# Layer-1 expert weight streaming: one down-projection block moved out of the ring into dead activation space, with down-projection operands read as two halves

A Trainium2 kernel in raw Bass, reviewed for correctness before it was run.

## The reference

~~~python
import jax, jax.numpy as jnp
from jax import lax
import numpy as np
D_MODEL = 1024
BATCH = 1
SEQ = 256
DEPTH = 2
GRID_W = 64
CTX_LEN = 256
EPS = 1e-6
GLA_HEADS = 4
GLA_DV = D_MODEL // 2 // GLA_HEADS
GLA_DK = GLA_DV // 2
GLA_RANK = 16
GLA_NORMALIZER = 16.0
GLA_CHUNK = 64
CONV_CH = D_MODEL // 2
CONV_WIDTH = 31
ATT_HEAD_DIM = 128
ATT_HEADS = D_MODEL // ATT_HEAD_DIM
ATT_KV_HEADS = max(1, ATT_HEADS // 4)
ATT_BLOCK = 128
ROPE_THETA = 10000.0
MOE_GROUPS = 4
MOE_EXPERTS_PER_GROUP = 4
MOE_EXPERTS = MOE_GROUPS * MOE_EXPERTS_PER_GROUP
MOE_TOP_K = 2
MOE_HIDDEN = D_MODEL // 2
N_EVEN = (DEPTH + 1) // 2
N_ODD = DEPTH // 2
EVEN_SPLITS = [GLA_HEADS * GLA_DK, GLA_HEADS * GLA_DK, GLA_HEADS * GLA_DV, GLA_HEADS * GLA_DV,
               GLA_RANK, GLA_RANK, CONV_CH, CONV_CH]
EVEN_IN = int(sum(EVEN_SPLITS))
EVEN_MIX = GLA_HEADS * GLA_DV + CONV_CH
ODD_IN = (ATT_HEADS + 2 * ATT_KV_HEADS) * ATT_HEAD_DIM
ODD_MIX = ATT_HEADS * ATT_HEAD_DIM
kernel_name = "hybrid_gla_conv_gqa_hmoe_dit"
def rms_norm(x):
    xf = x.astype(jnp.float32)
    return (xf * lax.rsqrt(jnp.mean(xf * xf, axis=-1, keepdims=True) + EPS)).astype(x.dtype)
def layer_norm(x, g, b):
    xf = x.astype(jnp.float32)
    mu = jnp.mean(xf, axis=-1, keepdims=True)
    var = jnp.mean(jnp.square(xf - mu), axis=-1, keepdims=True)
    return ((xf - mu) * lax.rsqrt(var + EPS)).astype(x.dtype) * g + b
def modulate(x, shift, scale):
    return rms_norm(x) * (1.0 + scale) + shift
def gla_chunked(q, k, v, log_a, s0):
    b_, h_, t_, dk = q.shape
    dv = v.shape[-1]
    n = t_ // GLA_CHUNK
    qc = q.reshape(b_, h_, n, GLA_CHUNK, dk)
    kc = k.reshape(b_, h_, n, GLA_CHUNK, dk)
    vc = v.reshape(b_, h_, n, GLA_CHUNK, dv)
    cum = jnp.cumsum(log_a.astype(jnp.float32).reshape(b_, h_, n, GLA_CHUNK, dk), axis=3)
    last = cum[:, :, :, -1:, :]
    q_t = qc * jnp.exp(cum)
    k_t = kc * jnp.exp(-cum)
    k_end = kc * jnp.exp(last - cum)
    mask = jnp.tril(jnp.ones((GLA_CHUNK, GLA_CHUNK), dtype=bool))
    att = jnp.where(mask, jnp.einsum('bhnid,bhnjd->bhnij', q_t, k_t), 0.0)
    o_intra = jnp.einsum('bhnij,bhnjv->bhniv', att, vc)
    u = jnp.einsum('bhnjd,bhnjv->bhndv', k_end, vc).astype(jnp.float32)
    chunk_decay = jnp.exp(last[:, :, :, 0, :])
    def step(s, inp):
        dec, uu = inp
        return dec[..., None] * s + uu, s
    s_final, s_prev = lax.scan(step, s0, (jnp.moveaxis(chunk_decay, 2, 0), jnp.moveaxis(u, 2, 0)))
    s_prev = jnp.moveaxis(s_prev, 0, 2)
    o_inter = jnp.einsum('bhnid,bhndv->bhniv', q_t, s_prev)
    o = (o_intra + o_inter).reshape(b_, h_, t_, dv).astype(v.dtype)
    return o, s_final
def even_mixer(h, s0_f, s0_b, w_in, dec_w_f, dec_b_f, dec_w_b, dec_b_b, gla_norm_g,
               conv_w, conv_b, conv_norm_g, conv_norm_b, w_out):
    b_, t_, _ = h.shape
    p = h @ w_in
    q, k, v, r, zf, zb, ca, cg = jnp.split(p, np.cumsum(EVEN_SPLITS)[:-1].tolist(), axis=-1)
    def heads(y, d):
        return y.reshape(b_, t_, GLA_HEADS, d).transpose(0, 2, 1, 3)
    q = heads(q, GLA_DK) * (GLA_DK ** -0.5)
    k = heads(k, GLA_DK)
    v = heads(v, GLA_DV)
    la_f = heads(jax.nn.log_sigmoid((zf @ dec_w_f + dec_b_f).astype(jnp.float32)) / GLA_NORMALIZER, GLA_DK)
    la_b = heads(jax.nn.log_sigmoid((zb @ dec_w_b + dec_b_b).astype(jnp.float32)) / GLA_NORMALIZER, GLA_DK)
    o_f, s_f = gla_chunked(q, k, v, la_f, s0_f)
    flip = lambda y: jnp.flip(y, axis=2)
    o_b, s_b = gla_chunked(flip(q), flip(k), flip(v), flip(la_b), s0_b)
    o = rms_norm(o_f + flip(o_b)) * gla_norm_g
    o = o.transpose(0, 2, 1, 3).reshape(b_, t_, GLA_HEADS * GLA_DV) * jax.nn.silu(r)
    u = ca * jax.nn.sigmoid(cg)
    u = lax.conv_general_dilated(u, conv_w, window_strides=(1,),
                                 padding=[(CONV_WIDTH // 2, CONV_WIDTH // 2)],
                                 dimension_numbers=('NWC', 'WIO', 'NWC'),
                                 feature_group_count=CONV_CH) + conv_b
    u = jax.nn.silu(layer_norm(u, conv_norm_g, conv_norm_b))
    out = jnp.concatenate([o, u.astype(o.dtype)], axis=-1) @ w_out
    return out, s_f, s_b
def axial_rope_tables(t_len):
    t = jnp.arange(t_len)
    row = (t // GRID_W).astype(jnp.float32)
    col = (t % GRID_W).astype(jnp.float32)
    pairs_per_axis = ATT_HEAD_DIM // 4
    inv = ROPE_THETA ** (-jnp.arange(pairs_per_axis, dtype=jnp.float32) / pairs_per_axis)
    ang = jnp.concatenate([row[:, None] * inv, col[:, None] * inv], axis=-1)
    return jnp.cos(ang), jnp.sin(ang)
def apply_rope(x, cos, sin):
    xf = x.astype(jnp.float32).reshape(*x.shape[:-1], -1, 2)
    x0, x1 = xf[..., 0], xf[..., 1]
    out = jnp.stack([x0 * cos - x1 * sin, x0 * sin + x1 * cos], axis=-1).reshape(x.shape)
    return out.astype(x.dtype)
def attn_project(h, w_in, q_norm_g, k_norm_g):
    b_, t_, _ = h.shape
    q, k, v = jnp.split(h @ w_in, [ATT_HEADS * ATT_HEAD_DIM, (ATT_HEADS + ATT_KV_HEADS) * ATT_HEAD_DIM], axis=-1)
    q = rms_norm(q.reshape(b_, t_, ATT_HEADS, ATT_HEAD_DIM)) * q_norm_g
    k = rms_norm(k.reshape(b_, t_, ATT_KV_HEADS, ATT_HEAD_DIM)) * k_norm_g
    v = v.reshape(b_, t_, ATT_KV_HEADS, ATT_HEAD_DIM)
    return q.transpose(0, 2, 1, 3), k.transpose(0, 2, 1, 3), v.transpose(0, 2, 1, 3)
def block_attention(q, k, v):
    b_, hq, tq, hd = q.shape
    kvh = k.shape[1]
    g = hq // kvh
    nb = tq // ATT_BLOCK
    qb = q.reshape(b_, kvh, g, nb, ATT_BLOCK, hd).transpose(3, 0, 1, 2, 4, 5)
    scale = hd ** -0.5
    def one_block(qi):
        s = jnp.einsum('bkgqd,bksd->bkgqs', qi, k).astype(jnp.float32) * scale
        p = jax.nn.softmax(s, axis=-1).astype(v.dtype)
        return jnp.einsum('bkgqs,bksd->bkgqd', p, v)
    o = lax.map(one_block, qb)
    return o.transpose(1, 0, 4, 2, 3, 5).reshape(b_, tq, hq * hd)
def odd_mixer(h_lat, h_ctx, cos, sin, w_in, q_norm_g, k_norm_g, w_out, need_ctx):
    q_c, k_c, v_c = attn_project(h_ctx, w_in, q_norm_g, k_norm_g)
    q_l, k_l, v_l = attn_project(h_lat, w_in, q_norm_g, k_norm_g)
    q_l = apply_rope(q_l, cos, sin)
    k_l = apply_rope(k_l, cos, sin)
    k_all = jnp.concatenate([k_c, k_l], axis=2)
    v_all = jnp.concatenate([v_c, v_l], axis=2)
    o_lat = block_attention(q_l, k_all, v_all) @ w_out
    o_ctx = block_attention(q_c, k_c, v_c) @ w_out if need_ctx else None
    return o_lat, o_ctx
def hier_moe(x, w_group, b_group, w_router, b_router, w_gate, w_up, w_down):
    g_logits = (x @ w_group).astype(jnp.float32) + b_group
    g_prob = jax.nn.softmax(g_logits, axis=-1)
    _, g_idx = lax.top_k(g_logits, 1)
    p_group = jnp.take_along_axis(g_prob, g_idx, axis=-1)
    e_all = jnp.einsum('nd,dge->nge', x, w_router).astype(jnp.float32) + b_router
    e_logits = jnp.einsum('ng,nge->ne', jax.nn.one_hot(g_idx[:, 0], MOE_GROUPS, dtype=jnp.float32), e_all)
    e_prob = jax.nn.softmax(e_logits, axis=-1)
    top_p, top_i = lax.top_k(e_prob, MOE_TOP_K)
    weights = p_group * top_p / jnp.sum(top_p, axis=-1, keepdims=True)
    expert_id = g_idx * MOE_EXPERTS_PER_GROUP + top_i
    combine = jnp.einsum('nk,nke->ne', weights, jax.nn.one_hot(expert_id, MOE_EXPERTS, dtype=jnp.float32))
    combine = combine.astype(x.dtype)
    y = jnp.zeros_like(x)
    for e in range(MOE_EXPERTS):
        hdn = jax.nn.silu(x @ w_gate[e]) * (x @ w_up[e])
        y = y + combine[:, e:e + 1] * (hdn @ w_down[e])
    return y
def setup_inputs(seed: int = 0) -> dict:
    key = jax.random.key(seed)
    ks = iter(jax.random.split(key, 40))
    def nrm(shape, s):
        return jax.random.normal(next(ks), shape, jnp.float32) * s
    D = D_MODEL
    return {
        "x": nrm((BATCH, SEQ, D), 1.0),
        "c": nrm((BATCH, D), 1.0),
        "ctx": nrm((BATCH, CTX_LEN, D), 1.0),
        "c_ctx": nrm((D,), 1.0),
        "ada_w": nrm((DEPTH, D, 6 * D), 0.5 * D ** -0.5),
        "ada_b": nrm((DEPTH, 6 * D), 0.02),
        "even_w_in": nrm((N_EVEN, D, EVEN_IN), D ** -0.5),
        "even_dec_w_f": nrm((N_EVEN, GLA_RANK, GLA_HEADS * GLA_DK), GLA_RANK ** -0.5),
        "even_dec_b_f": nrm((N_EVEN, GLA_HEADS * GLA_DK), 0.1),
        "even_dec_w_b": nrm((N_EVEN, GLA_RANK, GLA_HEADS * GLA_DK), GLA_RANK ** -0.5),
        "even_dec_b_b": nrm((N_EVEN, GLA_HEADS * GLA_DK), 0.1),
        "even_gla_norm_g": 1.0 + nrm((N_EVEN, GLA_DV), 0.02),
        "even_conv_w": nrm((N_EVEN, CONV_WIDTH, 1, CONV_CH), CONV_WIDTH ** -0.5),
        "even_conv_b": nrm((N_EVEN, CONV_CH), 0.02),
        "even_conv_norm_g": 1.0 + nrm((N_EVEN, CONV_CH), 0.02),
        "even_conv_norm_b": nrm((N_EVEN, CONV_CH), 0.02),
        "even_w_out": nrm((N_EVEN, EVEN_MIX, D), EVEN_MIX ** -0.5),
        "odd_w_in": nrm((N_ODD, D, ODD_IN), D ** -0.5),
        "odd_q_norm_g": 1.0 + nrm((N_ODD, ATT_HEAD_DIM), 0.02),
        "odd_k_norm_g": 1.0 + nrm((N_ODD, ATT_HEAD_DIM), 0.02),
        "odd_w_out": nrm((N_ODD, ODD_MIX, D), ODD_MIX ** -0.5),
        "moe_w_group": nrm((DEPTH, D, MOE_GROUPS), D ** -0.5),
        "moe_b_group": nrm((DEPTH, MOE_GROUPS), 0.01),
        "moe_w_router": nrm((DEPTH, D, MOE_GROUPS, MOE_EXPERTS_PER_GROUP), D ** -0.5),
        "moe_b_router": nrm((DEPTH, MOE_GROUPS, MOE_EXPERTS_PER_GROUP), 0.01),
        "moe_w_gate": nrm((DEPTH, MOE_EXPERTS, D, MOE_HIDDEN), D ** -0.5),
        "moe_w_up": nrm((DEPTH, MOE_EXPERTS, D, MOE_HIDDEN), D ** -0.5),
        "moe_w_down": nrm((DEPTH, MOE_EXPERTS, MOE_HIDDEN, D), MOE_HIDDEN ** -0.5),
        "final_norm_g": 1.0 + nrm((D,), 0.02),
    }
def reference(x, c, ctx, c_ctx, ada_w, ada_b, even_w_in, even_dec_w_f, even_dec_b_f, even_dec_w_b,
              even_dec_b_b, even_gla_norm_g, even_conv_w, even_conv_b, even_conv_norm_g, even_conv_norm_b,
              even_w_out, odd_w_in, odd_q_norm_g, odd_k_norm_g, odd_w_out, moe_w_group, moe_b_group,
              moe_w_router, moe_b_router, moe_w_gate, moe_w_up, moe_w_down, final_norm_g):
    b_, t_len, d_ = x.shape
    c_len = ctx.shape[1]
    cos, sin = axial_rope_tables(t_len)
    silu_c = jax.nn.silu(c)
    silu_cc = jax.nn.silu(c_ctx)
    for l in range(DEPTH):
        last = l == DEPTH - 1
        i = l // 2
        mod = (silu_c @ ada_w[l] + ada_b[l])[:, None, :]
        sh1, sc1, g1, sh2, sc2, g2 = jnp.split(mod, 6, axis=-1)
        cmod = silu_cc @ ada_w[l] + ada_b[l]
        csh1, csc1, cg1, csh2, csc2, cg2 = jnp.split(cmod, 6, axis=-1)
        h_lat = modulate(x, sh1, sc1)
        h_ctx = modulate(ctx, csh1, csc1)
        if l % 2 == 0:
            params = (even_w_in[i], even_dec_w_f[i], even_dec_b_f[i], even_dec_w_b[i], even_dec_b_b[i],
                      even_gla_norm_g[i], even_conv_w[i], even_conv_b[i], even_conv_norm_g[i],
                      even_conv_norm_b[i], even_w_out[i])
            s_zero = jnp.zeros((b_, GLA_HEADS, GLA_DK, GLA_DV), jnp.float32)
            o_ctx, s_f, s_b = even_mixer(h_ctx, s_zero, s_zero, *params)
            o_lat, _, _ = even_mixer(h_lat, s_f, s_b, *params)
        else:
            o_lat, o_ctx = odd_mixer(h_lat, h_ctx, cos, sin, odd_w_in[i], odd_q_norm_g[i],
                                     odd_k_norm_g[i], odd_w_out[i], not last)
        x = x + g1 * o_lat
        moe_params = (moe_w_group[l], moe_b_group[l], moe_w_router[l], moe_b_router[l],
                      moe_w_gate[l], moe_w_up[l], moe_w_down[l])
        if last:
            y = hier_moe(modulate(x, sh2, sc2).reshape(-1, d_), *moe_params)
            x = x + g2 * y.reshape(b_, t_len, d_)
        else:
            ctx = ctx + cg1 * o_ctx
            tokens = jnp.concatenate([modulate(x, sh2, sc2).reshape(-1, d_),
                                      modulate(ctx, csh2, csc2).reshape(-1, d_)], axis=0)
            y = hier_moe(tokens, *moe_params)
            n_lat = b_ * t_len
            x = x + g2 * y[:n_lat].reshape(b_, t_len, d_)
            ctx = ctx + cg2 * y[n_lat:].reshape(b_, c_len, d_)
    return rms_norm(x) * final_norm_g
_drawn_inputs = setup_inputs
def setup_inputs(seed=0):
    import zlib
    import numpy as np
    out = dict(_drawn_inputs(seed))
    spreads = {}
    factors = {'even_dec_b_f': 6.455,
     'even_dec_w_b': 2.841,
     'even_dec_b_b': 8.0,
     'even_gla_norm_g': 6.479,
     'even_conv_b': 8.0,
     'even_conv_norm_g': 8.0,
     'even_conv_norm_b': 7.544,
     'odd_q_norm_g': 22.813,
     'odd_k_norm_g': 23.188,
     'moe_b_group': 13.498,
     'moe_b_router': 29.609,
     'final_norm_g': 2.736}
    for name, (base, spread) in spreads.items():
        noise = np.random.default_rng([zlib.crc32(name.encode()), seed]).standard_normal(out[name].shape)
        drawn = base * np.exp(spread * noise) if base else spread * noise
        out[name] = __import__('jax').numpy.asarray(drawn.astype(out[name].dtype))
    for name, factor in factors.items():
        out[name] = (out[name] * factor).astype(out[name].dtype)
    return out
~~~

## The kernel before

This version passed the check below.

Parts that the change does not touch are left out, as marked.

~~~python
from contextlib import ExitStack
import numpy as np
import concourse.bass as bass
from concourse import mybir
ALU = mybir.AluOpType
ACT = mybir.ActivationFunctionType
F32 = mybir.dt.float32
I32 = mybir.dt.int32
U32 = mybir.dt.uint32
AX_X = mybir.AxisListType.X
P = 128
D = 1024
KC = D // P
NT = 4
NLAT = 2
H_GLA, DK, DV = 4, 64, 128
CHUNK = 64
NCH = NT * P // CHUNK
RANK = 16
CONV_CH, TAPS = 512, 31
HALO = TAPS // 2
SEG = 256 + 2 * HALO
NPT = CONV_CH // P
HEADS, KV, HD = 8, 2, 128
NEXP, EPG = 16, 4
HID = 512
HC = HID // P
CAP = (96, 64)
NARROW = 32
FULL = 2 * NT * P // (CAP[0] + NARROW + 1)
MAXOV = 2 * FULL + (2 * NT * P - FULL * (CAP[0] + NARROW + 1) > CAP[0])
assert MAXOV >= (2 * NLAT * P - 2) // CAP[1]
NTL = NEXP + MAXOV + 1
NE = (NEXP + 1, NEXP)
EPS = 1e-6
NO_TOKEN = 2 * NT * P
SLOTS = 6
BW = KC * 512
GRID_W = 64
C_ID, C_LO, C_UP, C_ONE, C_TRI, C_COS, C_SIN = 0, 128, 256, 384, 512, 640, 768
C_EPS, C_W4, C_E, C_TOK, C_SEL = 896, 897, 901, 917, 921
C_ADD = C_SEL + 12
C_THR = C_ADD + 3
C_SUM = C_THR + 2 * MAXOV
C_END = C_SUM + NEXP + EPG
A_Q, A_K, A_V, A_R, A_U, A_MIX = 0, 1024, 2048, 4096, 6144, 6144 + NPT * 2 * SEG
A_END = A_MIX + 4096
M_H2, M_XG, M_XT, M_HID, M_HT, M_Y, M_SM = 0, 2048, 4096, 6144, 7168, 8192, 10240
O_Q, O_KV, O_QT, O_KT, O_P, O_PT, O_O = 0, 2048, 4096, 6144, 7168, 8192, 10240
ADA_GROUPS = ((0, 0, 2, (1,)), (0, 2, 4, (4,)), (1, 0, 6, (1, 4)))
def constant_table():
    t = np.zeros((P, C_END), np.float32)
    r = np.arange(P)
    same = (r[:, None] // CHUNK) == (r[None, :] // CHUNK)
    t[:, C_ID:C_ID + P] = np.eye(P)
    t[:, C_LO:C_LO + P] = same & (r[:, None] <= r[None, :])
    t[:, C_UP:C_UP + P] = same & (r[:, None] >= r[None, :])
    t[:, C_ONE:C_ONE + P] = 1.0
    t[:, C_TRI:C_TRI + P] = r[:, None] < r[None, :]
    for i in range(NEXP + EPG):
        t[i::32, C_SUM + i] = 1.0
    for k in range(12):
        t[k::32, C_SEL + k] = 1.0
    for g, (_, a, n, scales) in enumerate(ADA_GROUPS):
        for s in scales:
            t[2 * (s - a):2 * (s - a) + 2, C_ADD + g] = 1.0
    tok = np.arange(NLAT * P)
    pairs = HD // 4
    inv = (np.float32(10000.0) ** (-np.arange(pairs, dtype=np.float32) / np.float32(pairs))).astype(np.float32)
    ang = np.concatenate([(tok // GRID_W).astype(np.float32)[:, None] * inv,
                          (tok % GRID_W).astype(np.float32)[:, None] * inv], axis=-1)
    for j in range(NLAT):
        t[:, C_COS + 64 * j:C_COS + 64 * j + 64] = np.cos(ang[j * P:(j + 1) * P])
        t[:, C_SIN + 64 * j:C_SIN + 64 * j + 64] = np.sin(ang[j * P:(j + 1) * P])
    t[:, C_EPS] = EPS
    t[:, C_W4:C_W4 + 4] = [4, 3, 2, 1]
    t[:, C_E:C_E + NEXP] = np.arange(NEXP)
    t[:, C_TOK:C_TOK + NT] = r[:, None] + P * np.arange(NT)[None, :] - NO_TOKEN
    for l in range(2):
        t[:, C_THR + MAXOV * l:C_THR + MAXOV * (l + 1)] = CAP[l] * np.arange(1, MAXOV + 1)
        if l == 0:
            t[:, C_THR + 1:C_THR + MAXOV] -= CAP[0] - NARROW
    return t
BESIDE = (("u", 0, 2), ("g", 1, 2), ("u", 1, 2))
def moe_blocks(l):
    out = [("g", l, 0), ("u", l, 0)]
    for e in range(1, NE[l]):
        out += [("g", l, e), ("u", l, e), ("d", l, e - 1)] if e < NEXP else [("g", l, e), ("d", l, e - 1), ("u", l, e)]
    return out + [("d", l, NE[l] - 1)]
def weight_stream():
    def ada(l, *n):
        return [("ada", l, k) for k in n]
    def ein(k):
        return [("ein", 0, k)]
    first = ada(0, 0, 2) + ein("cg") + ada(0, 1, 3)
    freed = ada(0, 0, 2, 1, 3) + ein("cg") + ada(0, *range(4, 12)) + ein("ca") + ada(1, 0, 1, 2) + ein("qk") + ada(1, 3, 4, 5, 6) + ein("v")
    freed += ada(1, *range(7, 12)) + ein("r")
    loaded = first + ein("ca") + ada(0, 4, 5, 6) + ada(0, *range(7, 12)) + ein("qk") + ada(1, 0, 1, 2, 3) + ein("v")
    loaded += ada(1, 4, 5, 6, 7) + ein("r") + ada(1, *range(8, 12))
    assert sorted(freed) == sorted(loaded)
    tail = [("eout", 0, 0), ("eout", 0, 1)] + moe_blocks(0)
    tail += [("oin", 0, 2), ("oin", 0, 0), ("oin", 0, 1), ("oout", 0, 0), ("oout", 0, 1)] + moe_blocks(1)
    return freed + tail, loaded + tail, len(freed)
def ring_places(freed, loaded, front):
    at = {b: k for k, b in enumerate(freed)}
    freed, loaded = ([b for b in blocks if b not in BESIDE] for blocks in (freed, loaded))
    slot, need = {}, {}
    for k, b in enumerate(loaded):
        slot[b] = k if k < SLOTS else slot[freed[k - SLOTS]]
        need[b] = 0 if k < SLOTS else at[freed[k - SLOTS]] + 1
    name = {slot[loaded[k]]: k % SLOTS for k in range(front, front + SLOTS)}
    nth, count = {}, [0] * SLOTS
    for b in loaded:
        slot[b] = name[slot[b]]
        count[slot[b]] += 1
        nth[b] = count[slot[b]]
    for n, b in enumerate(BESIDE):
        slot[b], nth[b], need[b] = SLOTS + n, sum(c[1] <= b[1] for c in BESIDE), 0
    after = range(len(freed), len(freed) + 3)
    order = sorted(at, key=at.get)
    return [slot[b] for b in order] + [k % SLOTS for k in after], [nth[b] for b in order], [need[b] for b in order]
def hybrid_dit(nc, A, out):
    stream, loads, front = weight_stream()
    SLOT, NTH, NEED = ring_places(stream, loads, front)
    at = {b: i for i, b in enumerate(stream)}
    ctx = ExitStack()
    with ctx:
        def sb(name, shape, dt=F32):
            return ctx.enter_context(nc.sbuf_tensor(name, shape, dt))
        sems = {}
        def sem(name):
            if name not in sems:
                sems[name] = ctx.enter_context(nc.semaphore(name))
            return sems[name]
        ring = sb("ring", [P, SLOTS, BW])
        xh = sb("xh", [P, 8 * D])
        gm = sb("gm", [P, 6 * D])
        ar = sb("ar", [P, A_END])
# ... lines 139 to 145 left out
        ps = ctx.enter_context(nc.psum_tensor("ps", [P, 8, 512], F32))
        h2_rows = nc.dram_tensor("h2_rows", (NT * P, D), F32, kind="Internal").ap()
        y_rows = nc.dram_tensor("y_rows", ((NEXP + MAXOV) * CAP[0], D), F32, kind="Internal").ap()
        x = xh[:, 0:4 * D].rearrange("p (j n) -> p j n", j=NT)
        hT = xh[:, 4 * D:8 * D].rearrange("p (c n) -> p c n", c=KC)
        hT_tail = xh[:, 6 * D:8 * D].rearrange("p (c n) -> p c n", c=KC)
        gb = gm[:, 0:4 * D].rearrange("p (k n) -> p k n", k=4)
        mla = gm[:, 4 * D:6 * D]
        beside = (xh[:, 4 * D:8 * D], xh[:, 2 * D:6 * D], gm[:, 2 * D:6 * D])
        ident = cst[:, C_ID:C_ID + P]
        ones = cst[:, C_ONE:C_ONE + P]
# ... lines 157 to 180 left out
        lastS, dec = view(A_U + 2048, 4, NCH), view(A_U + 2048 + 4 * NCH, 4, NCH)
        hflat, gflat = xh[:, 4 * D:8 * D], gm[:, 0:4 * D]
        def scratch(pt, o):
            return (gflat, hflat)[pt][:, 1024 * o:1024 * (o + 1)].rearrange("p (d n) -> p d n", d=2)
# ... lines 185 to 188 left out
        h2s, xg, xgT = view(M_H2, 2, D), view(M_XG, 2, D), view(M_XT, 2, KC, P)
        hid, hidT, yb = view(M_HID, 2, HID), view(M_HT, 2, HC, P), view(M_Y, 2, D)
        yg = [hflat[:, 0:2048].rearrange("p (k n) -> p k n", k=2), modrow, view(M_XT, 2, D), view(M_HID, 2, D)]
        last_mix = view(M_H2, 512)
# ... lines 193 to 206 left out
        R = {k: small(NT * n) for k, n in dict(
            gm=1, ge=4, gx=4, gs=1, pg=1, eq=4, sc=4, mx=1, ohg=4, el=4, m1=1, oh1=4, e2=4, m2=1,
            oh2=4, dd=1, ex=1, dn=1, rd=1, M12=32, MM=20, t12=32, lower=32,
            ek=2, r12=2, kk=2, ke=2, sl=2, ne=2, xk=2, tile=2, py=2, pb=2, tmp=16).items()}
        nov, inc, inc2 = (small(NEXP) for _ in range(3))
        cmp_c, cmp_t, ov_t = small(NEXP * MAXOV), small(2 * NT * MAXOV), small(17 * MAXOV)
        tile_hot = small(2 * NT * NTL)
        slot_hot = view(M_Y, 2 * NT, P)
        last_hot = small(NT * NARROW).rearrange("p (j n) -> p j n", j=NT)
        last_w, not_now = small(2 * NT), small(2 * NT)
        logitsT = view(M_Y + 2 * NT * P, 512)
        w1, w2 = sm[:, 0:4], sm[:, 4:8]
        key_rows, key_diag = view(M_H2, 8, P), view(M_H2 + 8 * P, 8, P)
        half = 2 * NLAT * NTL
        assert half + NTL + 9 <= 2 * NT * NTL
        slot_col, key_cols = tile_hot[:, half:half + NTL], tile_hot[:, half + NTL:half + NTL + 8]
        slot_of = tile_hot[:, half + NTL + 8:half + NTL + 9]
        mixw = hid[:, :, 256:512]
        pick = hidT[:, 0, 2, :].rearrange("p (j n) -> p j n", j=NLAT)
        count_row, place = hidT[:, 0, 3, 0:CAP[0]], hidT[:, 1, 3, 0:2 * NT]
        first_hot = view(M_HID, 2, NT * CAP[0])
        key_hit = yb[:, :, 512:1024]
        posy, posy_early = sm[:, 16:24].bitcast(I32), sm[:, 8:16].bitcast(I32)
        EARLY = NEXP - 2
        idx = sm[:, 24:24 + NTL].bitcast(I32)
        idxc = sm[:, 24 + NTL:26 + NTL].bitcast(I32)
        ov_n = sm[0:1, 26 + NTL:27 + NTL].bitcast(I32)
        ov_e = small(MAXOV)[0:1, :].bitcast(I32)
        assert 27 + NTL <= 60 and MAXOV <= NEXP
        block = ctx.enter_context(nc.Block())
        def arrival(i):
            return sem(f"block_in{min(SLOT[i], SLOTS)}")
        def arrived(eng, i):
            eng.wait_ge(arrival(i), 16 * NTH[i])
        def flat(i):
            return ring[:, SLOT[i], :] if SLOT[i] < SLOTS else beside[SLOT[i] - SLOTS]
        def blk(i):
            return flat(i).rearrange("p (c n) -> p c n", c=KC)
        UNITS = [("cg", n) for n in range(4)] + [("ca", n) for n in range(3)] + [("z", 0), ("ca", 3)]
        UNITS += [("qk", n) for n in range(4)] + [("v", n) for n in range(4)]
        UNITS += [("r", 0), ("t", 0), ("s", 0), ("r", 1), ("t", 1), ("s", 1), ("r", 2), ("r", 3)]
        Z_PARTS = 3
        def unit_bank(u):
            return u if UNITS[u][0] == "cg" else u % 2
        EB = (0, NE[0])
        XGB = ((0, 0), (NE[0] - NE[0] // 2, NE[0] // 2))
        LAST = NEXP
        ATT_BANK, KET_BANK, O_BANK = ((0, 1, 2, 3), (4, 5, 6, 7)), ((4, 5), (1, 3)), ((0, 2), (4, 6))
        KV_BANK = (((4, 5), (1, 3)), ((1, 3), (5, 7)))
        OUNITS = [("kv", 0), ("kv", 1), ("kv", 2), ("q0", 0), ("kv", 3), ("q0", 1), ("q1", 0), ("q1", 1)]
        N_SMALL = 8 + 2 * Z_PARTS
        SEQ = ([4, 5, 6, 7, 0, 1, 2, 3], [7, 6, 5, 4, 3, 2, 1, 0])
        def taken_by(u):
            return "dve" if UNITS[u] in [("ca", n) for n in range(4)] + [("s", 0)] else "act"
        def taken_count(u):
            eng = taken_by(u)
            return eng, sum(1 for v in range(u + 1) if taken_by(v) == eng)
        def wait_proj(eng, u):
            kind, n = UNITS[u]
            if kind == "s":
                eng.wait_ge(sem("cn_sum"), n + 1)
            elif n == 3:
                eng.wait_ge(sem("block_used"), at["ein", 0, kind] + 1)
            else:
                eng.wait_ge(sem("proj"), sum(1 for k, v in UNITS[:u + 1] if v != 3 and k != "s"))
        def oproj_last(u):
            return all(kind != OUNITS[u][0] for kind, _ in OUNITS[u + 1:])
        def wait_oproj(eng, u):
            if oproj_last(u):
                eng.wait_ge(sem("block_used"), at["oin", 0, {"kv": 2, "q0": 0, "q1": 1}[OUNITS[u][0]]] + 1)
# ... lines 277 to 294 left out
        OV_XGT, OV_GU, OV_SILU, OV_HID, OV_HIDT, OV_D, OV_Y, OV_MIX = range(1, 9)
        OV_STEPS = (OV_Y, OV_MIX)
        OV_PLACE = (at["d", 0, LAST], at["d", 1, NEXP - 1] + 1)
# ... lines 298 to 303 left out
        Y_BANK, LAST_Y_BANK = 3, 2
        IDX_BANK = (0, 3)
# ... lines 306 to 322 left out
        GATE_BANK = {(0, 2): (0, 2), (0, 5): (5, 7), (1, 2): (5, 6), (1, 5): (7, 1)}
        FIRST_IDX_BANK = (0, 4)
# ... lines 325 to 329 left out
        MOD_AT = {(0, 0): (0, 4, 0), (0, 1): (KC * 4, 8, 2), (1, 0): (KC * 12, 12, 0), (1, 1): (KC * 12, 12, 6)}
# ... lines 331 to 336 left out
        ADA_BANK = (6, 2, 2)
# ... lines 338 to 346 left out
        NORM = {(0, 0): (0, NT), (0, 1): (1, NT), (1, 0): (2, NT), (1, 1): (3, NLAT)}
        MS = {0: 1, 1: 2, 2: 2 + NT, 3: 5 + 2 * NT}
        MS_HEADS = 2 + 2 * NT
        MS_END = 5 + 2 * NT + NLAT
        SQBASE = {0: 0, 1: NT, 2: 2 * NT, 3: 3 * NT}
        NBASE = {1: 0, 2: NT, 3: 2 * NT}
        @block.sync
        def _(sp):
            def src(b):
# ... lines 356 to 362 left out
                    w = A["even_w_out" if kind == "eout" else "odd_w_out"]
                    return w[0, :, n * 512:(n + 1) * 512].rearrange("(c p) n -> p c n", c=KC)
                if kind == "oin":
                    return A["odd_w_in"][0, :, n * 512:(n + 1) * 512].rearrange("(p c) n -> p c n", c=KC)
                raise ValueError(kind)
            def expert_src(kind, l, e):
                if kind == "d":
                    return A["moe_w_down"][l, e, :, :].rearrange("(p c) n -> p (c n)", c=HC)
                return A["moe_w_gate" if kind == "g" else "moe_w_up"][l, e, :, :].rearrange(
                    "(p c) n -> p (c n)", c=KC)
            def load(i, s, wide=None):
                if NEED[i]:
                    sp.wait_ge(sem("block_used"), NEED[i])
                sp.dma_start(blk(i) if wide is None else wide, s).then_inc(arrival(i), 16)
            sp.dma_start(c_cols[:, 0, :], A["c"].rearrange("a (p c) -> p (a c)", c=KC)).then_inc(sem("c_in"), 16)
            sp.dma_start(c_cols[:, 1, :], A["c_ctx"].rearrange("(p c) -> p c", c=KC)).then_inc(sem("c_in"), 16)
            sp.dma_start(cst[:, :], A["consts"]).then_inc(sem("consts_in"), 16)
            def moe_stream(l):
                def expert_load(kind, e, to=None):
                    to = e if to is None else to
                    load(at[kind, l, to], expert_src(kind, l, e), wide=flat(at[kind, l, to]))
                for kind, e in [("g", 0), ("u", 0), ("g", 1), ("u", 1)]:
                    expert_load(kind, e)
                if l == 1:
                    sp.wait_ge(sem("block_used"), at["oin", 0, 1] + 1)
                    expert_load("g", 2)
                    sp.wait_ge(sem("q_rot"), 3)
                    expert_load("u", 2)
                expert_load("d", 0)
                if l == 0:
                    expert_load("g", 2)
                    sp.wait_ge(sem("h2_ps"), NT)
                    expert_load("u", 2)
                for kind, e in [("d", 1), ("g", 3), ("u", 3), ("d", 2), ("g", 4), ("u", 4)]:
                    expert_load(kind, e)
                if l == 1:
                    expert_load("d", 3)
                turn = [("d", 3), ("g", 5), ("u", 5), ("d", 4), ("g", 6), ("u", 6)]
                with sp.Fori(0, NEXP // 2 - 3) as t:
                    for kind, e in turn if l == 0 else turn[1:] + [("d", 5)]:
                        i = at[kind, l, e]
                        sp.wait_ge(sem("block_used"), NEED[i] + SLOTS * t)
                        sp.dma_start(flat(i), expert_src(kind, l, 2 * t + e)).then_inc(arrival(i), 16)
                if l == 0:
                    sp.wait_ge(sem("routed"), 1)
                    extra = sp.value_load(ov_e[:, 0:1], min_val=0, max_val=NEXP - 1)
                    for kind, e in [("d", NEXP - 3), ("g", NEXP - 1), ("u", NEXP - 1), ("d", NEXP - 2)]:
                        expert_load(kind, e)
                    expert_load("g", extra, LAST)
                    expert_load("d", NEXP - 1)
                    expert_load("u", extra, LAST)
                    overflow_stream(0)
                    expert_load("d", extra, LAST)
                else:
                    for kind, e in [("g", NEXP - 1), ("u", NEXP - 1), ("d", NEXP - 2)]:
                        expert_load(kind, e)
                    i = at["d", 1, NEXP - 1]
                    sp.wait_ge(sem("block_used"), NEED[i])
                    for h, done in enumerate((arrival(at["u", 1, 2]), arrival(i))):
                        sp.dma_start(flat(i)[:, 2 * D * h:2 * D * h + 2 * D],
                                     expert_src("d", 1, NEXP - 1)[:, 2 * D * h:2 * D * h + 2 * D]).then_inc(done, 16)
            def overflow_stream(l):
                i0 = OV_PLACE[l]
                first = 1 - l
                sp.wait_ge(sem("routed"), l + 1)
                n = sp.value_load(ov_n, min_val=0, max_val=MAXOV)
                with sp.If(n > first):
                    with sp.Fori(first, n) as t:
                        e = sp.value_load(ov_e[:, bass.ds(t, 1)], min_val=0, max_val=NEXP - 1)
                        for k, kind in enumerate("gud"):
                            sp.wait_ge(sem("block_used"), i0 + k - SLOTS + 1)
                            sp.dma_start(flat(i0 + k), expert_src(kind, l, e))\
                              .then_inc(sem(f"ov_weights{l}"), 16)
                        sp.wait_ge(sem(f"ov_step{l}"), OV_STEPS[l] * (t - first) + OV_D)
                        sp.sem_inc(sem("waits_passed"), 1)
            for b in loads[:front]:
                load(at[b], src(b))
            for b in stream[front:at[("g", 0, 0)]]:
                load(at[b], src(b))
            moe_stream(0)
            for b in stream[at[("d", 0, LAST)] + 1:at[("g", 1, 0)]]:
                if b == ("oin", 0, 2):
                    for p in range(2):
                        sp.wait_ge(sem(f"y_stored{p}"), 256)
                if b == ("oout", 0, 0):
                    sp.wait_ge(sem(f"yg_in{NT - 1}"), 32)
                load(at[b], src(b))
            moe_stream(1)
            overflow_stream(1)
            sp.wait_ge(sem("out_stored"), 16 * NLAT)
        @block.tensor
        def _(pe):
# ... lines 455 to 777 left out
            def rows_and_router(l):
# ... lines 779 to 818 left out
                M = R["MM"]
                end = 256 + 16 * (n + 1)
                for d in range(n + 1):
                    m = nc.tensor.matmul(ps[:, 1, 256 + 16 * d:end], cst[:, C_TRI:C_TRI + P] if d == 0 else ones,
                                         M[:, 0:16 * (n + 1 - d)], start=d == 0, stop=d == n, skip_group_check=True)
                m.then_inc(sem("ranks"), 1)
                if l == 1:
                    pe.wait_ge(sem("h2_act"), NT + NLAT)
# ... lines 827 to 862 left out
                for c in range(KC):
                    for q in range(4):
                        m = mm(ps[32 * q:32 * q + 32, int(up), 0:P], xgT[:, p, c, 0:NARROW],
                               w[:, c, q * P:(q + 1) * P], c == 0, c == KC - 1)
                return m
            def narrow_down(p, w):
                for c in range(HC):
                    for q in range(4):
                        m = mm(ps[32 * q:32 * q + 32, 5, 0:256], hidT[:, p, c, 0:NARROW],
                               w[:, c, 256 * q:256 * q + 256], c == 0, c == HC - 1)
                return m
            def do_down(l, p, w):
                if l == 0:
                    def tokens(g, c):
                        return hidT[:, p, c, 32 * g:32 * g + 32]
                    for c in range(HC):
                        for g in range(3):
                            mm(ps[32 * g:32 * g + 32, 5, :], tokens(g, c), w[:, c, 0:512], c == 0, c == HC - 1)
                        for g in range(2):
                            nc.tensor.matmul(ps[96:128, 5, 256 * g:256 * g + 256], tokens(g, c), w[:, c, 768:D],
                                             start=c == 0 and g == 0, stop=c == HC - 1 and g == 1,
                                             skip_group_check=True)
                    for c in range(HC):
                        for g in range(3):
                            mm(ps[32 * g:32 * g + 32, 6, 0:256], tokens(g, c), w[:, c, 512:768], c == 0, c == HC - 1)
                        m = mm(ps[96:128, 6, 0:256], tokens(2, c), w[:, c, 768:D], c == 0, c == HC - 1)
                    return m
                down_half(p, w, 0, Y_BANK)
                return down_half(p, w, 1, Y_BANK)
            def down_half(p, w, k, bank):
                for c in (2 * k, 2 * k + 1):
                    for h in range(2):
                        m = mm(ps[64 * h:64 * h + 64, bank, :], hidT[:, p, c % 2, 64 * (c // 2):64 * (c // 2) + 64],
                               w[:, c, h * 512:(h + 1) * 512], c == 0, c == HC - 1)
                return m
            def last_down():
                i, beside_u = at["d", 1, NEXP - 1], at["u", 1, 2]
                w = flat(i).rearrange("p (c n) -> p c n", c=HC)
                pe.wait_ge(sem("hidT_ready"), EB[1] + NEXP)
                pe.wait_ge(arrival(beside_u), 16 * NTH[beside_u] + 16)
                down_half(1, w, 0, LAST_Y_BANK)
                pe.wait_ge(arrival(i), 16 * NTH[i])
                down_half(1, w, 1, LAST_Y_BANK).then_inc(sem("block_used"), 1)
            def first_picked():
                pe.wait_ge(sem("picked"), 3)
                for c in range(KC):
                    for j in range(NLAT):
                        m = mm(ps[:, 2, CAP[1] * c:CAP[1] * (c + 1)], h2s[:, j, c * P:(c + 1) * P], pick[:, j, :],
                               j == 0, j == NLAT - 1)
                m.then_inc(sem("xgT_ps"), 1)
            def first_xt():
                pe.wait_ge(sem("xg_in0"), 16)
                for c in range(KC):
                    m = nc.tensor.transpose(ps[:, 3 + c // 4, (c % 4) * CAP[0]:(c % 4 + 1) * CAP[0]],
                                            xg[0:CAP[0], 0, c * P:(c + 1) * P], ident[0:CAP[0], 0:CAP[0]])
                m.then_inc(sem("xgT_ps"), 1)
            def gate_up(l, e, p, i, t, up):
                pe.wait_ge(arrival(i), 16 * NTH[i] + 16 * t)
                if not up:
                    if isinstance(e, int) and e == 0:
                        pe.wait_ge(sem("xgT_act"), l + 1)
                    if l == 0 or not (isinstance(e, int) and e == 0):
                        pe.wait_ge(sem("xgT_dve"), EB[l] + e + 1 - l)
                if not (isinstance(e, int) and e == 0 and l == 0):
                    pe.wait_ge(sem("hid_ready" if up else "silu_done"), EB[l] + e)
                if narrow(l, e):
                    narrow_product(p, up, blk(i)).then_inc(sem("block_used"), 1)
                else:
                    do_product(l, p, up, blk(i)).then_inc(sem("block_used"), 1)
            def down(l, e, p, i, t):
                pe.wait_ge(arrival(i), 16 * NTH[i] + 16 * t)
                pe.wait_ge(sem("hidT_ready"), EB[l] + e + 1)
                if not (isinstance(e, int) and e == 0):
                    if l == 0:
                        pe.wait_ge(sem("y_act"), e)
                    pe.wait_ge(sem("y_dve"), EB[l] + e)
                wd = flat(i).rearrange("p (c n) -> p c n", c=HC)
                if narrow(l, e):
                    narrow_down(p, wd).then_inc(sem("block_used"), 1)
                else:
                    do_down(l, p, wd).then_inc(sem("block_used"), 1)
            def do_mix(p):
                for j in range(NLAT):
                    for h in range(2):
                        m = nc.tensor.matmul(acc(j, h), mixw[64 * h:64 * h + 64, p, j * P:(j + 1) * P],
                                             yb[64 * h:64 * h + 64, p, 0:512], start=False, stop=True, skip_group_check=True)
                return m
            def mix_in(e, p):
                pe.wait_ge(sem("y_dve"), EB[1] + e + 1)
                do_mix(p).then_inc(sem("mixed"), 1)
            def key_spread():
                pe.wait_ge(sem("mix_src"), 2)
                pe.wait_ge(sem("hid_ready"), EB[1] + 1)
                mm(ps[:, 1, :], ones, key_diag[:, 0:4, :].rearrange("p a b -> p (a b)"))
                mm(ps[:, 3, :], ones, key_diag[:, 4:8, :].rearrange("p a b -> p (a b)")).then_inc(sem("mix_src_ps"), 1)
            def last_turned():
                pe.wait_ge(sem("mix_src"), 1)
                for j in range(NT):
                    for q in range(4):
                        m = mm(ps[32 * q:32 * q + 32, 7, j * P:(j + 1) * P], last_hot[:, j, :], ident)
                m.then_inc(sem("mix_src_ps"), 1)
            def mix_rows(j):
                if j == 0:
                    pe.wait_ge(sem("y_dve"), NE[0])
                if j >= 2:
                    pe.wait_ge(sem("mix_taken"), j - 1)
                b, cols = 4 + 2 * (j % 2), slice(j * P, (j + 1) * P)
                for half in range(2):
                    if half:
                        pe.wait_ge(sem("mixed"), 2 * j + 1)
# ... lines 973 to 1002 left out
                    step(2 * t + 5, 1, at["g", l, 5], t)
                step(NEXP - 2, 0, at["g", l, NEXP - 2], 0)
                n = pe.value_load(ov_n, min_val=0, max_val=MAXOV)
                step(NEXP - 1, 1, at["g", l, NEXP - 1], 0)
                if l == 0:
                    gate_up(0, LAST, 0, at["g", 0, LAST], 0, False)
                    down(0, NEXP - 1, 1, at["d", 0, NEXP - 1], 0)
                    gate_up(0, LAST, 0, at["u", 0, LAST], 0, True)
                    overflow(0, n)
                if l == 0:
                    down(0, LAST, 0, at["d", 0, LAST], 0)
                else:
                    last_down()
                    mix_in(NEXP - 2, 0)
                    mix_in(NEXP - 1, 1)
                    overflow(1, n)
            def overflow(l, n):
                i0, b = OV_PLACE[l], 1 - l
                first = 1 - l
                if l == 1:
                    pe.wait_ge(sem("mixed"), 2 * NT + NEXP)
                with pe.If(n > first):
                    if l == 0:
                        pe.wait_ge(sem("hid_ready"), NE[0])
                        pe.wait_ge(sem("y_act"), NEXP)
                        pe.wait_ge(sem("y_dve"), NEXP)
                    with pe.Fori(first, n) as k:
                        t = k - first
                        pe.wait_ge(sem(f"ov_step{l}"), OV_STEPS[l] * t + OV_XGT)
                        pe.wait_ge(sem(f"ov_weights{l}"), 48 * t + 48)
                        do_product(l, b, False, blk(i0))
                        do_product(l, b, True, blk(i0 + 1)).then_inc(sem(f"ov_step{l}"), 1)
                        pe.wait_ge(sem(f"ov_step{l}"), OV_STEPS[l] * t + OV_HIDT)
                        wd = flat(i0 + 2).rearrange("p (c n) -> p c n", c=HC)
                        do_down(l, b, wd).then_inc(sem(f"ov_step{l}"), 1)
                        if l == 0:
                            pe.wait_ge(sem("ov_step0"), OV_Y * t + OV_Y)
                        if l == 1:
                            pe.wait_ge(sem("ov_step1"), OV_MIX * t + OV_Y)
                            do_mix(0).then_inc(sem("ov_step1"), 1)
                            pe.wait_ge(sem("ov_step1"), OV_MIX * t + OV_MIX)
                if l == 1:
                    pe.sem_inc(sem("summed"), 1)
            def keys_turned():
                pe.wait_ge(sem("k_rot"), 1)
                for kv in range(KV):
                    for j in range(NT):
                        m = nc.tensor.transpose(ps[:, 4 + kv, j * P:(j + 1) * P], kv_tok[:, j, kv * HD:(kv + 1) * HD], ident)
                    m.then_inc(sem("qkT_ps"), 1)
            def odd_mixer():
                mix_rows(0)
                mix_rows(1)
                odd_rows_turned(0)
                for u, (kind, j) in enumerate(OUNITS):
                    if kind == "kv":
                        pe.wait_ge(sem("hT_act"), NBASE[2] + j + 1)
                        pe.wait_ge(sem("hT_dve"), NBASE[2] + j + 1)
                    i = at["oin", 0, {"kv": 2, "q0": 0, "q1": 1}[kind]]
                    if j == 0:
                        arrived(pe, i)
                    if u >= 2:
                        pe.wait_ge(sem("oproj_taken"), u - 1)
                    for c in range(KC):
                        m = mm(ps[:, u % 2, :], hT[:, c, j * P:(j + 1) * P], blk(i)[:, c, :], c == 0, c == KC - 1)
                    m.then_inc(sem("block_used" if oproj_last(u) else "oproj"), 1)
                    if kind == "kv" and j + 1 < NT:
                        odd_rows_turned(j + 1)
# ... lines 1070 to 1142 left out
        def _(act):
# ... lines 1144 to 1148 left out
            A_ = nc.scalar.activation
# ... lines 1150 to 1492 left out
        def _(dve):
# ... lines 1494 to 1498 left out
            V = nc.vector
# ... lines 1500 to 1581 left out
            def router(l):
# ... lines 1583 to 1641 left out
                link(V.tensor_tensor(r32("lower"), experts_row, r12("ek").unsqueeze(3).to_broadcast([P, 2, n, 16]), ALU.is_lt))
                dve.wait_ge(sem("ranks"), l + 1)
                cap = CAP[l]
                thr = cst[:, C_THR + MAXOV * l:C_THR + MAXOV * (l + 1)].unsqueeze(1)
                cc = cmp_c.rearrange("p (e k) -> p e k", e=NEXP)
                ct = cmp_t[:, 0:2 * n * MAXOV].rearrange("p (t k) -> p t k", t=2 * n)
                ranks = ps[:, 1, 256:256 + 16 * n].rearrange("p (j e) -> p j e", e=16)
                place_of = place[:, 0:2 * n].rearrange("p (e j) -> p e j", e=2)
                link(V.scalar_tensor_tensor(place_of.rearrange("p e j -> p j e"), ranks[:, :, 0:2], 1.0, r16("MM")[:, :, 0:2],
                                            ALU.add, ALU.mult))
                for e in range(2 - l):
                    hot = pick if l == 1 else first_hot[:, e, :].rearrange("p (j n) -> p j n", j=NT)
                    V.tensor_tensor(hot, count_row[:, 0:cap].unsqueeze(1).to_broadcast([P, n, cap]),
                                    place_of[:, e, :].unsqueeze(2).to_broadcast([P, n, cap]), ALU.is_equal)\
                        .then_inc(sem("picked"), 1)
                ranks = ranks.unsqueeze(1).to_broadcast([P, 2, n, 16])
                V.tensor_tensor(r32("t12"), r32("M12"), ranks, ALU.mult)
                link(V.tensor_tensor(cc, ps[:, 1, 256 + 16 * n:272 + 16 * n].unsqueeze(2).to_broadcast([P, NEXP, MAXOV]),
                                     thr.to_broadcast([P, NEXP, MAXOV]), ALU.is_gt))
# ... lines 1661 to 1775 left out
            def narrow_hidden_t(p):
                for q in range(4):
                    part = slice(32 * q, 32 * q + 32)
                    m = V.transpose(hidT[part, p, :, 0:NARROW], hid[part, p, 0:P].rearrange("s (i c) -> s c i", c=HC))
                return m
            def do_hidden_t(l, p):
                if l == 0:
                    for r in range(3):
                        cols = hid[32 * r:32 * r + 32, p, 0:3 * P].rearrange("s (q i c) -> s q c i", q=3, c=HC)
                        for q in range(3):
                            V.transpose(hidT[32 * q:32 * q + 32, p, :, 32 * r:32 * r + 32], cols[:, q, :, :])
                    for g in range(3):
                        m = V.transpose(hidT[96:P, p, :, 32 * g:32 * g + 32],
                                        hid[96:P, p, g * P:(g + 1) * P].rearrange("s (i c) -> s c i", c=HC))
                    return m
                for r in range(4):
# ... lines 1792 to 2043 left out
            def odd_mixer():
# ... lines 2045 to 2062 left out
                qh2_heads = qh2.rearrange("p j (h k) -> p j h k", h=4)
                free = [xh[:, 6 * D + 512 * k:6 * D + 512 * k + 512] for k in range(4)]
                def second_scaled(j):
                    root = rstd[:, 8 + 4 * j:12 + 4 * j].unsqueeze(2).to_broadcast([P, 4, HD])
# ... lines 2067 to 2121 left out
        def _(pool):
# ... lines 2123 to 2127 left out
            G = nc.gpsimd
# ... lines 2129 to 2272 left out
_INS = ["x", "c", "ctx", "c_ctx", "ada_w", "ada_b", "even_w_in", "even_dec_w_f", "even_dec_b_f", "even_dec_w_b",
# ... lines 2274 to 2276 left out
def kernel(**inputs):
# ... lines 2278 to 2282 left out
    for name, a in named:
        arrays[f"in_{name}"] = a
        handles[name] = nc.dram_tensor(f"in_{name}", a.shape, mybir.dt.from_np(a.dtype), kind="ExternalInput").ap()
    out = nc.dram_tensor("out_0", (1, 256, D), F32, kind="ExternalOutput").ap()
# ... lines 2287 to 2290 left out
~~~

## The change

The second layer's down-projection block of expert 2 gets a place of its own. It is split between the two 2·D-column ends of `xh` that are no longer needed once the router's rank matmuls have run. Taking it out of the six-slot ring lets the next six ring blocks be fetched one ring place earlier. The down product now takes its weights as two halves, so split and contiguous blocks share one code path.

~~~diff
--- before.py
+++ after.py
@@ -80,9 +80,9 @@
         t[:, C_THR + MAXOV * l:C_THR + MAXOV * (l + 1)] = CAP[l] * np.arange(1, MAXOV + 1)
         if l == 0:
             t[:, C_THR + 1:C_THR + MAXOV] -= CAP[0] - NARROW
     return t
-BESIDE = (("u", 0, 2), ("g", 1, 2), ("u", 1, 2))
+BESIDE = (("u", 0, 2), ("g", 1, 2), ("u", 1, 2), ("d", 1, 2))
 def moe_blocks(l):
     out = [("g", l, 0), ("u", l, 0)]
     for e in range(1, NE[l]):
         out += [("g", l, e), ("u", l, e), ("d", l, e - 1)] if e < NEXP else [("g", l, e), ("d", l, e - 1), ("u", l, e)]
@@ -239,8 +239,12 @@
         def arrived(eng, i):
             eng.wait_ge(arrival(i), 16 * NTH[i])
         def flat(i):
             return ring[:, SLOT[i], :] if SLOT[i] < SLOTS else beside[SLOT[i] - SLOTS]
+        SPLIT = at["d", 1, 2]
+        def down_halves(i):
+            parts = (xh[:, 0:2 * D], xh[:, 6 * D:8 * D]) if i == SPLIT else (flat(i)[:, 0:2 * D], flat(i)[:, 2 * D:4 * D])
+            return [w.rearrange("p (c n) -> p c n", c=2) for w in parts]
         def blk(i):
             return flat(i).rearrange("p (c n) -> p c n", c=KC)
         UNITS = [("cg", n) for n in range(4)] + [("ca", n) for n in range(3)] + [("z", 0), ("ca", 3)]
         UNITS += [("qk", n) for n in range(4)] + [("v", n) for n in range(4)]
@@ -392,12 +396,15 @@
                 if l == 0:
                     expert_load("g", 2)
                     sp.wait_ge(sem("h2_ps"), NT)
                     expert_load("u", 2)
-                for kind, e in [("d", 1), ("g", 3), ("u", 3), ("d", 2), ("g", 4), ("u", 4)]:
+                expert_load("d", 1)
+                if l == 1:
+                    sp.wait_ge(sem("ranks"), 2)
+                    load(SPLIT, expert_src("d", 1, 2).rearrange("p (a n) -> p a n", a=2),
+                         wide=xh[:, :].rearrange("p (a n) -> p a n", a=4)[:, 0::3, :])
+                for kind, e in [("g", 3), ("u", 3)] + [("d", 2)] * (1 - l) + [("g", 4), ("u", 4)] + [("d", 3)] * l:
                     expert_load(kind, e)
-                if l == 1:
-                    expert_load("d", 3)
                 turn = [("d", 3), ("g", 5), ("u", 5), ("d", 4), ("g", 6), ("u", 6)]
                 with sp.Fori(0, NEXP // 2 - 3) as t:
                     for kind, e in turn if l == 0 else turn[1:] + [("d", 5)]:
                         i = at[kind, l, e]
@@ -892,13 +899,13 @@
             def down_half(p, w, k, bank):
                 for c in (2 * k, 2 * k + 1):
                     for h in range(2):
                         m = mm(ps[64 * h:64 * h + 64, bank, :], hidT[:, p, c % 2, 64 * (c // 2):64 * (c // 2) + 64],
-                               w[:, c, h * 512:(h + 1) * 512], c == 0, c == HC - 1)
+                               w[k][:, c % 2, h * 512:(h + 1) * 512], c == 0, c == HC - 1)
                 return m
             def last_down():
                 i, beside_u = at["d", 1, NEXP - 1], at["u", 1, 2]
-                w = flat(i).rearrange("p (c n) -> p c n", c=HC)
+                w = down_halves(i)
                 pe.wait_ge(sem("hidT_ready"), EB[1] + NEXP)
                 pe.wait_ge(arrival(beside_u), 16 * NTH[beside_u] + 16)
                 down_half(1, w, 0, LAST_Y_BANK)
                 pe.wait_ge(arrival(i), 16 * NTH[i])
@@ -935,9 +942,9 @@
                 if not (isinstance(e, int) and e == 0):
                     if l == 0:
                         pe.wait_ge(sem("y_act"), e)
                     pe.wait_ge(sem("y_dve"), EB[l] + e)
-                wd = flat(i).rearrange("p (c n) -> p c n", c=HC)
+                wd = down_halves(i) if l else flat(i).rearrange("p (c n) -> p c n", c=HC)
                 if narrow(l, e):
                     narrow_down(p, wd).then_inc(sem("block_used"), 1)
                 else:
                     do_down(l, p, wd).then_inc(sem("block_used"), 1)
@@ -1032,9 +1039,9 @@
                         pe.wait_ge(sem(f"ov_weights{l}"), 48 * t + 48)
                         do_product(l, b, False, blk(i0))
                         do_product(l, b, True, blk(i0 + 1)).then_inc(sem(f"ov_step{l}"), 1)
                         pe.wait_ge(sem(f"ov_step{l}"), OV_STEPS[l] * t + OV_HIDT)
-                        wd = flat(i0 + 2).rearrange("p (c n) -> p c n", c=HC)
+                        wd = down_halves(i0 + 2) if l else flat(i0 + 2).rearrange("p (c n) -> p c n", c=HC)
                         do_down(l, b, wd).then_inc(sem(f"ov_step{l}"), 1)
                         if l == 0:
                             pe.wait_ge(sem("ov_step0"), OV_Y * t + OV_Y)
                         if l == 1:
~~~

## The check

The check is the build for the chip, then a run in the instruction-level simulator with its race detector on. The run must end, and the outputs must be finite and agree with the reference within bounds. The ways it can end:

A. it passes
B. a data race: two accesses to the same memory (SBUF, PSUM or DRAM) that nothing orders, a PSUM bank conflict among them
C. a semaphore race: a wait that different increments can meet, or an increment or clear that is not ordered with a wait and can change what the wait sees
D. deadlock or hang: instructions wait on each other for ever, whether the build finds the cycle, the simulator stops, or the run times out
E. NaN or inf turns up in an output or on the way
F. wrong values: finite, but they differ from the reference by more than the check allows
G. a read of memory that was never written or still holds another tile's data, or an access out of bounds
H. the build refuses the kernel: no space, an operand or instruction that the hardware rules do not allow, or a check of the builder such as low-precision accumulation
I. the chip stops the program with an error

## The review, before the run

**Ring reuse in the SP loop (least trusted).** `ring_places` drops every `BESIDE` block from the ring, but `at` still counts all blocks. Number layer 1's stream from g0 = 0:
- g0 0, u0 1, g1 2, u1 3, d0 4, g2 5, u2 6, d1 7
- g3 8, u3 9, d2 10, g4 11, u4 12, d3 13
- g5 14, u5 15, d4 16, g6 17, u6 18, d5 19, g7 20

Before the change the ring ran g0 u0 g1 u1 d0 d1 g3 u3 d2 g4 u4 d3 g5… So g5 reused g3's slot, u5 u3's and d4 d2's. Their `NEED` values were 9, 10 and 11.

Without d2 the ring is g0 u0 g1 u1 d0 d1 g3 u3 g4 u4 d3 g5 u5 d4 g6 u6 d5 g7…
- g5 replaces d1, `NEED` 8.
- u5 replaces g3, `NEED` 9.
- d4 replaces u3, `NEED` 10.
- g6, u6 and d5 replace g4, u4 and d3, `NEED` 12, 13 and 14.

These are right for trip 0. Later trips use `sp.wait_ge(sem("block_used"), NEED[i] + SLOTS * t)`, which assumes the block replaced lies exactly six stream positions before the one replaced a trip later. At t = 1:
- g7 overwrites g5 (position 14) and needs 15; the wait is 14.
- u7 overwrites u5 and needs 16; the wait is 15.
- d6 overwrites d4 and needs 17; the wait is 16.
- g8, u8 and d7 need 18, 19 and 20, and wait for exactly those.

Three loads in each of trips 1 to 4 are released one block early. At count 14 the PE has finished d3, and its next block in stream order is g5. The d5 load just before g7 on SP also waits for 14, so it gives no cover. g7's DMA may write the slot that the PE is still to read for g5. SP has not even observed g5's own DMA landing, so the two writes are unordered too. The Trainium skill's "DMA: Bandwidth & Descriptors" says DMAs issued on one queue are not ordered in their writes.

The same gap puts g5's and g7's increments in flight together on one `block_in` semaphore, which `gate_up` waits on. That is a semaphore hazard as well. The overlapping slot access is the more direct report. In time the FIFO may keep the values right, but no semaphore edge does.

**Slot periodicity.** g7/g5, u7/u5, d6/d4, g8/g6, u8/u6 and d7/d5 still share slots, so the fixed `flat(i)` in the loop and the `16 * t` arrival counts hold. Load order matches the ring: d1, d2, g3, u3, g4, u4, d3, then g5… The loads after the loop use exact `NEED` values.

**Shared arrival semaphore.** `NTH` for the layer-1 beside blocks becomes 4, so g2, u2 and d2 all wait for 64, the sum of all four loads. `last_down` waits for 80, which the first half of d15 supplies. Balanced.

**Deadlock.** g2 now also waits for d2's load, which waits for `ranks` ≥ 2. The PE raises that before expert 0. d0 and d1, ahead on SP, need only the `oout` blocks used. No cycle.

**The split buffer.** `xh[:, 6D:8D]` is `hT_tail`; the rank matmuls presumably follow its PE readers. `xh[:, 0:2D]` is the latent residual. Whether it is dead by `ranks` 2 depends on omitted code; mixing accumulates in `acc` with `start=False`, which suggests the residual is already there. This is a second, weaker suspicion.

**Shapes.** `[:, 0::3, :]` of four 2048-column parts picks parts 0 and 3, giving [128, 2, 2048], equal to the source. `down_half` reads `w[k][:, c % 2, …]` with c = 2k and 2k+1, correct for both halves. `flat(SPLIT)` would index past `beside`, but both conditionals avoid it. All `down_half` callers pass a pair of halves.

**Overflow places.** The `after` slots shrink with the filtered list and stay six behind the last ring blocks. Safe.

**Numerics.** Same products, same accumulation order.

Chances: A 5%, B 72%, C 13%, D 2%, E 1%, F 4%, G 1%, H 2%, I 0%.
Forecast: B

## The result

The version failed with a data race.

~~~text
RaceCondition: Single-core race (core 0)
WRITE(ring) without proper synchronization with prior op READ(ring) which is PE instruction #3617, but this WRITE is only synchronized with PE instructions through #3616. The current op is SDMA packets on HWDGE queue of SP (qSPDynamicHW) engines 0,1,2,3,4,5,6,7,8,9,10,11,12,13,14,15 (#110 on engine 0).
Prior Instruction I-3650 :  PE Matmult wait:S[silu_done]>=R[PE_tmp_3646] out=[dt.float32@ps_set:[[4096, 64], [1, 256]]] in=[dt.float32@ring_set+4096:[[24576, 128], [4, 128], [1, 2]], dt.float32@ar_set+5120:[[12528, 128], [1, 64]]] start_tensor_calc=True stop_tensor_calc=False tile_size=(128, 64) tile_position=(0, 0) 
Current Instruction I-341 :  SP DMACopy out=[dt.float32@ring_set+4096:[[24576, 128], [1, 4096]], R64[SP_bcreg0_lo:SP_bcreg0_hi]] in=[dt.float32@in_moe_w_gate_set:R[SP_tmp_339][[4096, 128], [1, 4096]], R64[SP_bcreg0_lo:SP_bcreg0_hi]] queue=qSPDynamicHW mode=Copy oob_is_err=True cce_op=AluOpType.bypass single_packet=False ant_dge_precooked=True  update:S[block_in1]+=16
~~~

## The repair

A later version passed the same check. Against the failing version:

~~~diff
--- before.py
+++ after.py
@@ -398,21 +398,26 @@
                     sp.wait_ge(sem("h2_ps"), NT)
                     expert_load("u", 2)
                 expert_load("d", 1)
                 if l == 1:
                     sp.wait_ge(sem("ranks"), 2)
                     load(SPLIT, expert_src("d", 1, 2).rearrange("p (a n) -> p a n", a=2),
                          wide=xh[:, :].rearrange("p (a n) -> p a n", a=4)[:, 0::3, :])
                 for kind, e in [("g", 3), ("u", 3)] + [("d", 2)] * (1 - l) + [("g", 4), ("u", 4)] + [("d", 3)] * l:
                     expert_load(kind, e)
+                if l == 1:
+                    for kind, e in [("g", 5), ("u", 5), ("d", 4), ("g", 6), ("u", 6), ("d", 5)]:
+                        expert_load(kind, e)
                 turn = [("d", 3), ("g", 5), ("u", 5), ("d", 4), ("g", 6), ("u", 6)]
-                with sp.Fori(0, NEXP // 2 - 3) as t:
-                    for kind, e in turn if l == 0 else turn[1:] + [("d", 5)]:
+                if l == 1:
+                    turn = [("g", 7), ("u", 7), ("d", 6), ("g", 8), ("u", 8), ("d", 7)]
+                with sp.Fori(0, NEXP // 2 - 3 - l) as t:
+                    for kind, e in turn:
                         i = at[kind, l, e]
                         sp.wait_ge(sem("block_used"), NEED[i] + SLOTS * t)
                         sp.dma_start(flat(i), expert_src(kind, l, 2 * t + e)).then_inc(arrival(i), 16)
                 if l == 0:
                     sp.wait_ge(sem("routed"), 1)
                     extra = sp.value_load(ov_e[:, 0:1], min_val=0, max_val=NEXP - 1)
                     for kind, e in [("d", NEXP - 3), ("g", NEXP - 1), ("u", NEXP - 1), ("d", NEXP - 2)]:
                         expert_load(kind, e)
                     expert_load("g", extra, LAST)
~~~

## Why

**The fault.** Adding `("d", 1, 2)` to `BESIDE` takes one block out of the ring. `ring_places` drops it from the slot sequence, but `at` still counts it as a stream position. The steady state is unharmed. What breaks is the assumption in the layer-1 load loop that trip 0 is already steady: `sp.wait_ge(sem("block_used"), NEED[i] + SLOTS * t)`.

**Positions.** `freed` has 29 blocks, `eout` 2, `moe_blocks(0)` 51, `oin` and `oout` 5, so layer 1's g0 is at 87. Then d1 is at 94, d3 at 100, g5 at 101, u5 at 102 and d4 at 103.

**Slots.** In the filtered list, u2 of layer 0 is missing too, so g0 has index 86. After it come u0, g1, u1, d0, d1 (91), g3, u3, g4, u4, d3, g5 (97), u5, d4, g6, u6, d5, g7 (103). Indices 91, 97 and 103 are all 1 mod 6. Slot 1 therefore holds d1, then g5, then g7, g9 and so on.

**The waits.** g5 overwrites d1, so `NEED` is 95, which is right at t = 0. At t = 1 the loop waits for 95 + 6 = 101 before writing g7. g7 overwrites g5, which is at 101, so the wait should be 102. The distance from d1 to g5 is seven positions, because d2 lies between them without using a ring slot. The same unit is missing for the first u and the first d of each trip: 102 against 103, and 103 against 104. The second half of the turn (g6, u6, d5) replaces blocks after d2 and is exact. The shortfall repeats on trips 1 to 4.

**The message.** `ring_set+4096` with `BW` = 4096 is slot 1, and `block_in1` agrees. The source is `in_moe_w_gate_set` at a register offset. An overflow load would raise `ov_weights1` instead, so this is the loop's gate load. The prior read waits on `silu_done` against a register and writes bank 0, which marks a gate product inside the PE's loop. Its 64 tokens match `CAP[1]`. `ar_set+5120` is `M_XT` plus 1024, so p = 1, an odd expert. An odd gate is read in slot 1 while a later odd gate is written there. The write is covered through #3616 and the read is #3617, which fits a wait one block short. The first pair that can collide is g5 read and g7 written at t = 1. The message does not print the trip.

**The repair.** It loads g5, u5, d4, g6, u6 and d5 with `expert_load`, so each uses its own `NEED`. The loop then starts from `turn = [("g", 7), ("u", 7), ("d", 6), ("g", 8), ("u", 8), ("d", 7)]`. `NEED` of g7 is 102, and from there each replaced block really lies six positions after the one replaced a trip earlier. `sp.Fori` loses one trip (`NEXP // 2 - 3 - l`), so the loop still ends at g14, u14 and d13.

This is a cure: each of these loads now waits for the count that follows the last reader of its slot. All the added lines belong to it. `for kind, e in turn:` only drops the old conditional, and layer 0 keeps its turn and its five trips.

**Not settled.** The run stopped at this pair, so the u and d shortfalls are arithmetic, not reported races. The split buffer in `xh` is unchanged in the repaired version, which passed, so the check found no fault in it.

## On a chip

The wait would be one block short on a chip too. The Trainium skill's big-picture architecture page says engines run in parallel and synchronize only through semaphores, so g7's weights could land in slot 1 while the PE still reads g5's and give a wrong product. Whether that happens depends on timing, because d5's load is queued ahead of g7's; no chip run is shown.

## The review in hindsight

The review was right, and the deciding step was comparing the block replaced at trip 0 with the one replaced at trip 1. "g7 overwrites g5 (position 14) and needs 15; the wait is 14" is the reported race in relative positions, and "its next block in stream order is g5" matches the message's #3616 against #3617. It also separated the exact half of the turn (g8, u8, d7) from the short half. Checking only `NEED` at t = 0, where every value is correct, would have passed the loop.

Its second suspicion, the liveness of `xh[:, 0:2D]` at `ranks` 2, did not materialise: the repaired version keeps that buffer and passes. The review rightly ranked it below the ring and tied it to omitted code. The semaphore hazard it named beside the race follows from the same short wait and was not what the tool reported first. No real flaw in the argument.

## What to carry to other kernels

When a block leaves a ring but stays in the count that releases slots, the distance between successive users of a slot is no longer constant around that block. A loop that waits for a base value plus a fixed step per trip can fall short across the irregular stretch; check the wait at every trip, not trip 0 alone, against the last reader of the block overwritten. Peeling the irregular trip with exact per-block waits and rebasing the loop, as the repair did, kept the fixed step valid here.
